# A change to a kernel

A Trainium2 kernel in raw Bass. Each change is traced through the code before it is run; then its result is given, and at the end why.

## The inputs

From the reference program:

~~~python
D_MODEL = 1024
BATCH = 1
SEQ = 256
DEPTH = 1
D_CONV = D_MODEL
CONV_WIDTH = 31
N_HEADS = 8
HEAD_DIM = 64
V_DIM = 2 * HEAD_DIM
ROT_DIM = HEAD_DIM // 4
ROPE_THETA = 500000.0
Q_BLOCK = 128
QK_W = N_HEADS * 2 * HEAD_DIM
V_W = N_HEADS * V_DIM
N_EXPERTS = 32
TOP_K = 4
D_FF = D_MODEL
SWIGLU_ALPHA = 1.702
SWIGLU_LIMIT = 7.0
EPS = 1e-6
IN_COLS = 2 * D_CONV + 2 * QK_W + V_W + 2 * D_MODEL
kernel_name = 'hybrid_conformer_diffattn_moe_block'
_drawn_inputs = setup_inputs
def setup_inputs(seed: int = 0) -> dict:
    key = jax.random.key(seed)
    ks = jax.random.split(key, 32)
    f32 = jnp.float32
    L = DEPTH
    def nrm(k, shape, scale):
        return jax.random.normal(k, shape, f32) * scale
    return {
        'x': nrm(ks[0], (BATCH, SEQ, D_MODEL), 1.0),
        'c': nrm(ks[1], (BATCH, D_MODEL), 1.0),
        'positions': (jnp.arange(SEQ, dtype=jnp.int32)[None, :]
                      + jax.random.randint(ks[2], (BATCH, 1), 0, 1024, dtype=jnp.int32)),
        'w_ada': nrm(ks[3], (L, D_MODEL, 6 * D_MODEL), 0.5 * D_MODEL ** -0.5),
        'b_ada': nrm(ks[4], (L, 6 * D_MODEL), 0.02),
        'norm1_g': 1.0 + nrm(ks[5], (L, D_MODEL), 0.1),
        'w_in': nrm(ks[6], (L, D_MODEL, IN_COLS), D_MODEL ** -0.5),
        'conv_w': nrm(ks[7], (L, CONV_WIDTH, D_CONV), CONV_WIDTH ** -0.5),
        'conv_b': nrm(ks[8], (L, D_CONV), 0.02),
        'conv_ln_g': 1.0 + nrm(ks[9], (L, D_CONV), 0.1),
        'conv_ln_b': nrm(ks[10], (L, D_CONV), 0.02),
        'w_conv_out': nrm(ks[11], (L, D_CONV, D_MODEL), D_CONV ** -0.5),
        'b_conv_out': nrm(ks[12], (L, D_MODEL), 0.02),
        'q_norm_g': 1.0 + nrm(ks[13], (L, HEAD_DIM), 0.1),
        'k_norm_g': 1.0 + nrm(ks[14], (L, HEAD_DIM), 0.1),
        'lambda_q1': nrm(ks[15], (L, HEAD_DIM), 0.1),
        'lambda_k1': nrm(ks[16], (L, HEAD_DIM), 0.1),
        'lambda_q2': nrm(ks[17], (L, HEAD_DIM), 0.1),
        'lambda_k2': nrm(ks[18], (L, HEAD_DIM), 0.1),
        'subln_g': 1.0 + nrm(ks[19], (L, V_DIM), 0.1),
        'w_attn_out': nrm(ks[20], (L, V_W, D_MODEL), V_W ** -0.5),
        'b_gate': nrm(ks[21], (L, 2 * D_MODEL), 0.02),
        'w_o': nrm(ks[22], (L, D_MODEL, D_MODEL), D_MODEL ** -0.5),
        'norm2_g': 1.0 + nrm(ks[23], (L, D_MODEL), 0.1),
        'w_router': nrm(ks[24], (L, D_MODEL, N_EXPERTS), D_MODEL ** -0.5),
        'b_router': nrm(ks[25], (L, N_EXPERTS), 0.01),
        'w_up': nrm(ks[26], (L, N_EXPERTS, D_MODEL, 2 * D_FF), D_MODEL ** -0.5),
        'b_up': nrm(ks[27], (L, N_EXPERTS, 2 * D_FF), 0.02),
        'w_down': nrm(ks[28], (L, N_EXPERTS, D_FF, D_MODEL), D_FF ** -0.5),
        'b_down': nrm(ks[29], (L, N_EXPERTS, D_MODEL), 0.02),
    }
def setup_inputs(seed=0):
    import zlib
    import numpy as np
    out = dict(_drawn_inputs(seed))
    spreads = {}
    factors = {'conv_b': 6.231,
     'conv_ln_g': 3.539,
     'conv_ln_b': 8.0,
     'b_conv_out': 6.887,
     'q_norm_g': 4.637,
     'k_norm_g': 5.349,
     'lambda_q1': 6.327,
     'lambda_k1': 8.0,
     'lambda_q2': 6.476,
     'lambda_k2': 8.0,
     'subln_g': 2.964,
     'b_gate': 8.0,
     'b_router': 4.571,
     'b_up': 8.0,
     'b_down': 8.0}
    for name, (base, spread) in spreads.items():
        noise = np.random.default_rng([zlib.crc32(name.encode()), seed]).standard_normal(out[name].shape)
        drawn = base * np.exp(spread * noise) if base else spread * noise
        out[name] = __import__('jax').numpy.asarray(drawn.astype(out[name].dtype))
    for name, factor in factors.items():
        out[name] = (out[name] * factor).astype(out[name].dtype)
    return out
~~~

## The kernel

This version passes the check below. Parts that the changes do not touch are left out, as marked.

~~~python
import math
from contextlib import ExitStack
import concourse.bass as bass
from concourse import mybir
F32 = mybir.dt.float32
BF16 = mybir.dt.bfloat16
I32 = mybir.dt.int32
U32 = mybir.dt.uint32
ALU = mybir.AluOpType
ACT = mybir.ActivationFunctionType
AX = mybir.AxisListType.X
P = 128
T = 256
TT = T // P
D = 1024
KD = D // P
NB = 512
HEADS = 8
HD = 64
VD = 128
ROT = 16
HALF = ROT // 2
THETA = 500000.0
TAPS = 31
PAD = TAPS - 1
EXPERTS = 32
TOPK = 4
SLOTS = 32
UCOLS = 64
GROUPS = P // SLOTS
CHUNKS = 6
EPS = 1e-6
PARTS = 5
MEAN_AT, VAR_AT = 2, 4
ALPHA = 1.702
LIMIT = 7.0
LAM_INIT = 0.2
SUBLN = 1.0 - LAM_INIT
BLOCKF = KD * NB
RING = 6
NSLOT = 11
GATE_SLOT, VALUE_SLOT, HEAD_SLOT, X_SLOT, SMALL_SLOT = 6, 7, 8, 9, 10
SLOT_ORDER = (0, VALUE_SLOT, 1, 2, 3, GATE_SLOT, 4, 5, HEAD_SLOT, X_SLOT, SMALL_SLOT)
MASKED = -1e30
UNROUTED = -4096.0
TWO_PI = 6.283185307179586
TWO_PI_HI = 6.28125
TWO_PI_MID = 0.0019350051879882812
TWO_PI_LO = 3.0199159819567e-07
ROUND = 12582912.0
PI_F = 3.1415925
def build(nc, x, c, positions, w_ada, b_ada, norm1_g, w_in, conv_w, conv_b, conv_ln_g, conv_ln_b,
# ... lines 53 to 55 left out
    with ctx:
        def sb(name, shape, dt=F32):
            return ctx.enter_context(nc.sbuf_tensor(name, shape, dt))
        def sem(name):
            return ctx.enter_context(nc.semaphore(name))
        W = sb("weights", [P, NSLOT * BLOCKF])
        def slot(i, a=0, b=BLOCKF):
            return W[:, BLOCKF * i + a:BLOCKF * i + b]
        buf_c = sb("buf_c", [P, TT, D])
        buf_d = sb("buf_d", [P, KD, T])
        u_conv = sb("u_conv", [P, KD, PAD + T])
        late = sb("late", [P, 3 * D // 2])
        ident = sb("ident", [P, P])
        unit_ends = sb("unit_ends", [1, EXPERTS], I32)
# ... lines 70 to 72 left out
        qkT = slot(HEAD_SLOT).rearrange("p (a h t) -> p a h t", a=2, h=HEADS)
        conv_acc = slot(X_SLOT, 0, 2 * D).rearrange("p (k t) -> p k t", k=KD)
        x_tok = slot(X_SLOT, 2 * D).rearrange("p (t d) -> p t d", t=TT)
        carved = 0
        def small(shape, dt=F32):
            nonlocal carved
            size = math.prod(shape[1:])
            width = (size + 1) // 2 if dt == BF16 else size
            flat = W[0:shape[0], BLOCKF * SMALL_SLOT + carved:BLOCKF * SMALL_SLOT + carved + width]
            carved += width
            assert carved <= BLOCKF
            flat = flat if dt == F32 else flat.bitcast(dt)
            if len(shape) == 2:
                return flat
            names = "abc"[:len(shape) - 1]
            return flat.rearrange(f"p ({' '.join(names)}) -> p {' '.join(names)}", **dict(zip(names, shape[1:])))
# ... lines 89 to 100 left out
        ada_bias = early[:, 0:3 * NB].rearrange("p (g n) -> p g n", g=3)
        convw_rows = early[0:TAPS, 4 * NB:6 * NB]
        col_rows = early[0:40, 6 * NB:6 * NB + P]
        lam_in = early[:, 3200:3456].rearrange("p (i e) -> p i e", i=4)
# ... lines 105 to 110 left out
        area_q = buf_d[:, :, :].rearrange("p a b -> p (a b)")
        area_k = u_conv[:, :, :].rearrange("p a b -> p (a b)")
        Cmb = area_q[:, 0:T]
        xgT = area_q[:, T:2 * T].rearrange("p (r s) -> p r s", r=2)
        act = area_q[:, 512:768]
        actT = area_q[:, 768:1024].rearrange("p (r s) -> p r s", r=2)
        xg = area_q[:, 1024:1280]
        combT, rankT, routedT = (area_q[0:EXPERTS, 512 + T * i:512 + T * i + T] for i in range(3))
        ubase = area_q[0:EXPERTS, 1280:1280 + UCOLS]
        u_end = area_q[0:3 * EXPERTS, 1344:1344 + UCOLS]
        oe = area_q[:, 1536:2048]
        pick = area_k[:, 0:TT * SLOTS].rearrange("p (t s) -> p t s", t=TT)
        pickw = area_k[:, 64:64 + TT * P].rearrange("p (t s) -> p t s", t=TT)
        lg = area_k[:, 320:384].rearrange("p (t e) -> p t e", t=TT)
        onehot = area_k[0:3 * EXPERTS, 384:384 + UCOLS]
        place_s = area_k[:, 448:448 + P].rearrange("p (g s) -> p g s", g=GROUPS)
        sel = area_k[0:3 * EXPERTS, 576:576 + SLOTS // 2].bitcast(BF16)
        glu = area_k[:, 592:848]
        comb4 = glu.rearrange("p (k e) -> p k e", e=EXPERTS)
        lin = area_k[:, 848:1104]
        sg = area_k[:, 1104:1360]
        upos = area_k[:, 1360:1488].rearrange("p (t u) -> p t u", t=TT)
        uwt = area_k[:, 1488:1616].rearrange("p (t u) -> p t u", t=TT)
        gate2 = area_k[:, 1616:1616 + NB]
        ebias = late[0:3 * EXPERTS, :].bitcast(BF16)
        ebias_f, ebias_r = area_k[0:3 * EXPERTS, 0:D], area_k[0:3 * EXPERTS, D:2 * D]
        modrow2 = late[:, 0:2 * NB].rearrange("p (a n) -> p a n", a=2)
        modrow = modrow2[:, 0, :]
        qk_junk = small([P, T])
        bias_f = v_tok[0:96, 0, 0:NB]
        bias_b = small([96, NB], BF16)
        bsel = small([96, 6, P], BF16)
        ln_std = small([P, T])
        identb = small([P, P], BF16)
        maskb = small([P, 3 * P], BF16)
        ones = small([P, P])
        wr = small([P, KD, EXPERTS])
        upper = small([P, TT, T])
        cT = small([P, KD])
        c_sig = small([P, KD])
        c_act = small([P, KD, 32])
        convw = small([P, KD, 32])
        cols = small([P, 40])
        mod1 = small([P, 2, KD])
        lam = small([P, 8])
        pos_i = small([P, TT], I32)
        pos_f = small([P, TT])
        inv_f = small([P, HALF])
        eps = small([P, 1])
        ssq = small([P, 16])
        rstd = small([P, 16])
        qk_ss = small([P, 2, 8])
        aT = small([P, 384])
# ... lines 164 to 170 left out
        topn = small([P, TT * TOPK])
        tw = small([P, TT * TOPK])
        tsum = small([P, TT])
        comb = small([P, TT, EXPERTS])
        routed = small([P, TT, EXPERTS])
        iota_e = small([P, UCOLS])
        iota_s = small([P, GROUPS, SLOTS])
        tri = small([EXPERTS, 2, 3, EXPERTS])
        ecol = small([3 * EXPERTS, 10])
        PS = [ctx.enter_context(nc.psum_tensor(f"bank{i}", [P, NB], F32)) for i in range(8)]
        UP, GX, DOWN, TR = PS[0], PS[1], PS[2], PS[3]
        Y = [[PS[4], PS[5]], [PS[6], PS[7]]]
        blk_full = [sem(f"blk_full{i}") for i in range(RING)]
        w_full = [sem(f"w_full{i}") for i in range(NSLOT)]
        chunk_used = [sem(f"chunk{j}_used") for j in range(CHUNKS)]
        in_c, in_x, in_rows, in_cols, in_small, in_bias, in_norm2, in_moe, in_rowsb, in_eb, in_rows2 = (
            sem(n) for n in ("in_c", "in_x", "in_rows", "in_cols", "in_small", "in_bias", "in_norm2", "in_moe", "in_rowsb",
                             "in_eb", "in_rows2"))
        made = sem("constants_made")
        zeroed = sem("bias_rows_zeroed")
        c_ready, ada_done, xT_done = (sem(n) for n in ("c_ready", "ada_done", "xT_done"))
        xn_ready, h1T_low, h1T_high = (sem(n) for n in ("xn_ready", "h1T_low", "h1T_high"))
        bank_full = [sem(f"bank_full{i}") for i in range(4)]
        bank_free = [sem(f"bank_free{i}") for i in range(4)]
        glu_sig, qk_ready, rope_ready, rope_arg = (sem(n) for n in ("glu_sig", "qk_ready", "rope_ready", "rope_arg"))
        act_step, dve_step, x_ssq = sem("act_step"), sem("dve_step"), sem("x_ssq")
        sc_full, s_max, exp_done, pa_ready, o_ready = (
            sem(n) for n in ("sc_full", "s_max", "exp_done", "pa_ready", "o_ready"))
        on_ready, lam_arg = (
            sem(n) for n in ("on_ready", "lam_arg"))
        conv_done, csq_ready, ln_ready, sw_sig, swish_ready = (
            sem(n) for n in ("conv_done", "csq_ready", "ln_ready", "sw_sig", "swish_ready"))
        gate_ready, mixed, x1_ready, h2_ready = (
            sem(n) for n in ("gate_ready", "mixed", "x1_ready", "h2_ready"))
        lg_ready, tw_ready, routed_ready, comb_ready, m_ready, oh_ready, units_ready = (
            sem(n) for n in ("lg_ready", "tw_ready", "routed_ready", "comb_ready", "m_ready",
                             "oh_ready", "units_ready"))
        mod_ready, ebias_ready, gate2_ready, bias_step, conv_sum = (
            sem(n) for n in ("mod_ready", "ebias_ready", "gate2_ready", "bias_step", "conv_sum"))
        pick_ready, pickw_ready, sel_ready, gathered, xs_ready, xt_done, xc_ready = (
            sem(n) for n in ("pick_ready", "pickw_ready", "sel_ready", "gathered", "xs_ready", "xt_done", "xc_ready"))
        glu_ready, sg_ready, act_ready, t_done, actT_ready, oe_ready, combined = (
            sem(n) for n in ("glu_ready", "sg_ready", "act_ready", "t_done", "actT_ready", "oe_ready", "combined"))
        UP_DONE, DOWN_DONE = chunk_used[3], chunk_used[5]
        out_left, out_right, stored, u_step = sem("out_left"), sem("out_right"), sem("stored"), sem("u_step")
        def block_of(w, col):
            return w[0, :, col:col + NB].rearrange("(k p) n -> p k n", p=P)
        def ada_block(col, i):
            return w_ada[0, :, col:col + 4 * NB].rearrange("(p k) n -> p k n", k=KD)[:, 2 * i:2 * i + 2, :]
# ... lines 220 to 239 left out
        SHIFT = (RING - len(blocks)) % RING
        def place(n):
            return (n + SHIFT) % RING
        def blk(n, k=KD):
            return W[:, place(n) * BLOCKF:(place(n) + 1) * BLOCKF].rearrange("p (k n) -> p k n", k=k)
        def parts_of(n):
            return 2 if CONV0 <= n < CONV0 + 4 else 1
        loads_before = [sum(parts_of(m) for m in range(n + 1) if place(m) == place(n)) for n in range(len(blocks))]
        used = {}
        def used_by(n, use):
            used[n] = (bank_full[use % 4], use // 4 + 1)
        def chunk_slot(e, j):
            return (CHUNKS * e + j) % NSLOT
        def chunk_landed(e, j):
            return 16 * ((CHUNKS * e + j) // NSLOT + 1)
        def wslot(e, j):
            return slot(SLOT_ORDER[chunk_slot(e, j)])
        def up_chunk(e, g):
            return wslot(e, g).rearrange("p (r n) -> p r n", r=2)
        def down_chunk(e, h):
            return wslot(e, 4 + h).rearrange("p (g r n) -> p g r n", g=2, r=2)
        order = [("mod1", 0), ("mod1T", 0), ("convwT", 0), ("colsT", 0)] + [("conv", i) for i in range(8)]
        order += [("ada", 0)] + [("qk", i) for i in range(8)]
        order += [("ada", 1)] + [("v", i) for i in range(4)] + [("qkT", i) for i in range(8)]
# ... lines 264 to 276 left out
        use_of = {what: n for n, what in enumerate(order)}
        M1_USE, MT1_USE, CWT_USE, CLT_USE = (use_of[n, 0] for n in ("mod1", "mod1T", "convwT", "colsT"))
        CONV_USE = use_of["conv", 0]
        QK_USE = use_of["qk", 0]
        V_USE = use_of["v", 0]
        QKT_USE = use_of["qkT", 0]
        ADA_USE = [use_of["ada", 0], use_of["ada", 1]]
        YC_USE = [use_of["y_conv", i] for i in range(4)]
        OT_USE = use_of["oT", 0]
        YA_USE = use_of["y_attn", 0]
        MT_USE = use_of["mixT", 0]
        WO_USE = use_of["w_o", 0]
        H2T_USE = [use_of["h2T", i] for i in range(4)]
        LG_USE = [use_of["logits", i] for i in range(TT)]
        RT_USE = use_of["routing", 0]
        TOT_USE = use_of["totals", 0]
        CNT_USE = use_of["counts", 0]
        END_USE = use_of["ends", 0]
        UN_USE = use_of["units", 0]
        MEAN_USE, VAR_USE = use_of["mean", 0], use_of["var", 0]
        def gate_use(h):
            return use_of["gate", h]
        def aT_use(h):
            return use_of["aT", h]
        def o_use(h):
            return use_of["o", h]
# ... lines 303 to 307 left out
        for i in range(4):
            used_by(CONV0 + i, CONV_USE + 2 * i + 1)
            used_by(QK0 + i, QK_USE + 2 * i + 1)
            used_by(GATE0 + i, gate_use(2 * i + 1))
# ... lines 312 to 317 left out
        def bank(use):
            return PS[use % 4]
        def full(eng, use):
            eng.wait_ge(bank_full[use % 4], use // 4 + 1)
        def fill(pe, use):
            if use >= 4:
                pe.wait_ge(bank_free[use % 4], use // 4)
        block = ctx.enter_context(nc.Block())
        @block.sync
        def _(sp):
            sp.dma_start(cT[:], c.rearrange("b (p k) -> p (b k)", k=KD)).then_inc(in_c, 16)
            for n, src in enumerate(blocks):
# ... lines 330 to 355 left out
                for half in range(parts_of(n)):
                    pair = parts_of(n) == 2
                    sp.dma_start(dst[:, :, T * half:T * half + T] if pair else dst,
                                 src[:, :, half, :] if pair else src).then_inc(blk_full[place(n)], 16)
            def load_chunk(e, j):
                if j < 4:
                    src = w_up[0, e, 2 * P * j:2 * P * j + 2 * P, :].rearrange("(p r) n -> p (r n)", r=2)
                    dst = wslot(e, j)
                else:
                    src = w_down[0, e, NB * (j - 4):NB * (j - 4) + NB, :].rearrange("(g p r) n -> p g (r n)", g=2, r=2)
                    dst = wslot(e, j).rearrange("p (g n) -> p g n", g=2)
                sp.dma_start(dst, src).then_inc(w_full[chunk_slot(e, j)], 16)
# ... lines 368 to 401 left out
        def _(pool):
            g = nc.gpsimd
            n = 0
            def step(ins):
                nonlocal n
                n += 1
                ins.then_inc(made, 1)
                pool.wait_ge(made, n)
            step(g.memset(ones[:], 1.0))
            step(g.affine_select(out=ident[:], in_=ones[:], pattern=[[-1, P]], base=0, channel_multiplier=1,
# ... lines 412 to 426 left out
            for q in range(3):
                step(g.affine_select(out=bsel[32 * q:32 * q + 32, :, :], in_=bsel[32 * q:32 * q + 32, :, :],
                                     pattern=[[-1, 6], [0, P]], base=0, channel_multiplier=1,
                                     compare_op=ALU.is_equal, fill=0.0))
            step(g.iota(iota_e[:], pattern=[[1, UCOLS]], base=0, channel_multiplier=0,
                        allow_small_or_imprecise_dtypes=True))
            step(g.iota(iota_s[:], pattern=[[0, GROUPS], [1, SLOTS]], base=0, channel_multiplier=0,
                        allow_small_or_imprecise_dtypes=True))
            for j in range(HALF):
                step(g.memset(inv_f[:, j:j + 1], float(THETA ** (-2.0 * j / ROT))))
            step(g.memset(u_conv[:, :, 0:PAD], 0.0))
            pool.wait_ge(in_rowsb, 16 * 6)
            m = 0
            def part(ins, sem_, n):
                ins.then_inc(sem_, 1)
                pool.wait_ge(sem_, n)
            def parts(dst, src, rest, sem_, n):
                part(g.tensor_copy(dst[0:96, :], src[0:96, :]), sem_, n + 1)
                part(g.tensor_tensor(rest[0:96, :], src[0:96, :], dst[0:96, :], ALU.subtract), sem_, n + 2)
                for q in (1, 2):
                    rows = slice(32 * q, 32 * q + 32)
                    part(g.tensor_copy(dst[rows, :], rest[rows, :]), sem_, n + 2 + q)
                part(g.tensor_tensor(dst[64:96, :], rest[64:96, :], dst[64:96, :], ALU.subtract), sem_, n + PARTS)
            parts(bias_b, bias_f, bias_f, bias_step, 0)
            for gi in range(2):
                pool.wait_ge(bank_free[ADA_USE[gi] % 4], ADA_USE[gi] // 4 + 1)
            pool.wait_ge(sc_full, HEADS)
            for gi in range(4):
                for q in range(4):
                    pool.dma_start(modb[32 * q:32 * q + 32, gi // 2:4:2, NB * (gi % 2):NB * (gi % 2) + NB],
                                   modrow2[32 * gi:32 * gi + 32, :, :]).then_inc(mod_ready, 16)
            pool.wait_ge(mod_ready, 16 * 16)
            pool.wait_ge(swish_ready, KD)
            for piece in range(3):
                src = b_up[0, :, D * piece:D * piece + D] if piece < 2 else b_down[0]
                dst = ebias[:, D * piece:D * piece + D]
                for q in range(3):
                    pool.dma_start(ebias_f[32 * q:32 * q + 32, :], src).then_inc(in_eb, 16)
                pool.wait_ge(in_eb, 48 * (piece + 1))
                parts(dst, ebias_f, ebias_r, ebias_ready, PARTS * piece)
        MADE = 1 + 1 + 1 + 1 + 2 + 1 + TT + (1 + 2) + (1 + 3) + 1 + 1 + HALF + 1
        @block.scalar
        def _(act_e):
            s = nc.scalar
            def load(dst, src, into):
                act_e.dma_start(dst, src).then_inc(into, 16)
            act_e.wait_ge(in_c, 16)
            s.activation(c_sig[:], cT[:], ACT.Sigmoid).then_inc(act_step, 1)
            act_e.wait_ge(zeroed, 1)
# ... lines 476 to 488 left out
            for k in range(4):
                s.activation(h1T[:, k, :], PS[4 + k // 2][:, T * (k % 2):T * (k % 2) + T], ACT.Identity,
                             scale=mod1[:, 1, k:k + 1], bias=mod1[:, 0, k:k + 1]).then_inc(h1T_low, 1)
            act_e.wait_ge(rope_arg, 1)
            s.activation(rope[:, 6:8, :, :].rearrange("p a t j -> p (a t j)"),
                         rope[:, 4:6, :, :].rearrange("p a t j -> p (a t j)"), ACT.Sin).then_inc(rope_ready, 1)
            act_e.wait_ge(lam_arg, 1)
            s.activation(lam[:, 2:4], lam[:, 0:2], ACT.Exp).then_inc(lam_arg, 1)
            for k in range(KD):
                full(act_e, CONV_USE + k)
                if k >= 2:
                    act_e.wait_ge(bank_free[(CONV_USE + k - 2) % 4], (CONV_USE + k - 2) // 4 + 1)
                s.activation(sg_conv[:, k % 2, :], bank(CONV_USE + k)[:, T:2 * T], ACT.Sigmoid).then_inc(glu_sig, 1)
            for i in range(8):
                full(act_e, QK_USE + i)
                if i:
                    act_e.wait_ge(qk_ready, 2 * i - 1)
                s.activation(qk_sq, bank(QK_USE + i)[:, :], ACT.Square).then_inc(glu_sig, 1)
                act_e.wait_ge(qk_ready, 2 * i + 1)
                s.activation(qk_ss[:, 1, :], qk_ss[:, 0, :], ACT.Sqrt, scale=1.0 / HD, bias=eps[:]).then_inc(glu_sig, 1)
            act_e.wait_ge(bias_step, PARTS)
            for i in range(4):
# ... lines 511 to 513 left out
            for i in range(8):
                full(act_e, QKT_USE + i)
                dst = (qT if i < 4 else kT)[:, 2 * (i % 4):2 * (i % 4) + 2, :]
                s.copy(dst, bank(QKT_USE + i)[:, :].rearrange("p (h t) -> p h t", h=2)).then_inc(
                    bank_free[(QKT_USE + i) % 4], 1)
            def keep_aT(h):
                use = aT_use(h)
                full(act_e, use)
                s.copy(aT[:], bank(use)[:, 0:384]).then_inc(bank_free[use % 4], 1)
            def attended(h):
                use = o_use(h)
                full(act_e, use)
                for tt in range(TT):
                    s.activation(qk_junk[:, P * tt:P * tt + P], bank(use)[:, P * tt:P * tt + P], ACT.Square,
                                 accum_out=ssq[:, tt * 8 + h:tt * 8 + h + 1]).then_inc(o_ready, 1)
            for h in range(HEADS):
# ... lines 530 to 544 left out
                if h == MEAN_AT + 1:
                    act_e.wait_ge(bank_free[MEAN_USE % 4], MEAN_USE // 4 + 1)
                    s.activation(u_conv[:, :, 0:T], conv_acc[:], ACT.Square).then_inc(csq_ready, 1)
                if h == VAR_AT:
                    full(act_e, VAR_USE)
                    s.activation(ln_std[:], bank(VAR_USE)[:, 0:T], ACT.Sqrt, scale=1.0 / D, bias=eps[:]).then_inc(
                        bank_free[VAR_USE % 4], 1)
                if h == VAR_AT + 1:
                    act_e.wait_ge(ln_ready, 1)
                    for k in range(KD):
                        s.activation(u_conv[:, k, 0:T], conv_acc[:, k, :], ACT.Sigmoid, scale=cols[:, 8 + k:9 + k],
                                     bias=cols[:, 16 + k:17 + k]).then_inc(sw_sig, 1)
            keep_aT(HEADS - 1)
            attended(HEADS - 1)
# ... lines 559 to 562 left out
            for i in range(4):
                full(act_e, OT_USE + i)
                s.activation(oT[:, 4 * (i % 2):4 * (i % 2) + 4, P * (i // 2):P * (i // 2) + P],
                             bank(OT_USE + i)[:, :].rearrange("p (k t) -> p k t", k=4), ACT.Copy,
                             scale=cols[:, 25:26]).then_inc(bank_free[(OT_USE + i) % 4], 1)
            for i in range(4):
                full(act_e, MT_USE + i)
# ... lines 570 to 607 left out
        def _(dve):
            v = nc.vector
            n = 0
            def step(ins):
                nonlocal n
                n += 1
                ins.then_inc(dve_step, 1)
                dve.wait_ge(dve_step, n)
            step(v.memset(eps[:], EPS))
            step(v.memset(bias_f, 0.0))
            step(v.memset(ada_bias[:, 0, :], 0.0))
            v.memset(col_rows, 0.0).then_inc(zeroed, 1)
            dve.wait_ge(act_step, 1)
            v.tensor_tensor(c_act[:], c_sig[:].unsqueeze(2).to_broadcast([P, KD, 32]),
                            cT[:].unsqueeze(2).to_broadcast([P, KD, 32]), ALU.mult).then_inc(c_ready, 1)
            dve.wait_ge(x_ssq, TT + 1)
            step(v.reciprocal(rstd[:, 0:TT], rstd[:, 0:TT]))
            for tt in range(TT):
                v.tensor_scalar(h1[:, tt, :], x_tok[:, tt, :], rstd[:, tt:tt + 1], None, ALU.mult).then_inc(xn_ready, 1)
            full(dve, CWT_USE)
            v.tensor_copy(convw[:, :, 0:TAPS], bank(CWT_USE)[:, 0:KD * TAPS].rearrange("p (k w) -> p k w", k=KD)).then_inc(
                bank_free[CWT_USE % 4], 1)
            full(dve, CLT_USE)
            step(v.tensor_copy(cols[:], bank(CLT_USE)[:, 0:40]))
            v.tensor_scalar(cols[:, 25:26], cols[:, 24:25], SUBLN, None, ALU.mult).then_inc(bank_free[CLT_USE % 4], 1)
            dve.wait_ge(in_rows, 16)
            full(dve, M1_USE)
            v.tensor_tensor(modrow, bank(M1_USE)[:, :], ada_bias[:, 0, :], ALU.add).then_inc(bank_free[M1_USE % 4], 1)
            full(dve, MT1_USE)
            mod1T = bank(MT1_USE)[:, :].rearrange("p (j i r) -> p i j r", j=4, i=4)
            halves = mod1[:, :, :].rearrange("p s (i j) -> p s i j", i=2)
            step(v.tensor_copy(halves[:, 0, :, :], mod1T[:, 0:2, :, 0]))
            v.scalar_tensor_tensor(halves[:, 1, :, :], mod1T[:, 2:4, :, 0], 1.0,
                                   cols[:, 32:40].rearrange("p (i j) -> p i j", i=2), ALU.add, ALU.mult).then_inc(
                                       bank_free[MT1_USE % 4], 1)
            dve.wait_ge(bank_free[MT1_USE % 4], MT1_USE // 4 + 1)
            dve.wait_ge(xT_done, 4)
            for k in range(4, KD):
                v.tensor_scalar(h1T[:, k, :], PS[4 + k // 2][:, T * (k % 2):T * (k % 2) + T], mod1[:, 1, k:k + 1],
                                mod1[:, 0, k:k + 1], ALU.mult, ALU.add).then_inc(h1T_high, 1)
            dve.wait_ge(in_small, 16 * 8)
            dve.wait_ge(made, MADE)
            step(v.tensor_copy(pos_f[:], pos_i[:]))
            ang = rope[:, 0, :, :]
            for tt in range(TT):
                step(v.tensor_scalar(rope[:, 0, tt, :], inv_f[:], pos_f[:, tt:tt + 1], None, ALU.mult))
            for k, (turn, add) in enumerate(((0.25, TWO_PI / 4), (0.0, 0.0))):
                r, t = rope[:, 4 + k, :, :], rope[:, 1, :, :]
                step(v.tensor_scalar(t, ang, 1.0 / TWO_PI, turn, ALU.mult, ALU.add))
                step(v.tensor_scalar(t, t, ROUND, None, ALU.add))
                step(v.tensor_scalar(t, t, -ROUND, None, ALU.add))
                step(v.scalar_tensor_tensor(r, t, -TWO_PI_HI, ang, ALU.mult, ALU.add))
                step(v.scalar_tensor_tensor(r, t, -TWO_PI_MID, r, ALU.mult, ALU.add))
                step(v.scalar_tensor_tensor(r, t, -TWO_PI_LO, r, ALU.mult, ALU.add))
                step(v.tensor_scalar(r, r, add, None, ALU.add))
                ins = v.tensor_scalar(r, r, PI_F, -PI_F, ALU.min, ALU.max)
                if k == 0:
                    step(ins)
                else:
                    ins.then_inc(rope_arg, 1)
            for i in range(2):
                step(v.tensor_tensor(lam_in[:, 2 * i, :], lam_in[:, 2 * i, :], lam_in[:, 2 * i + 1, :], ALU.mult))
                ins = v.tensor_reduce(lam[:, i:i + 1], lam_in[:, 2 * i, :], axis=AX, op=ALU.add)
                if i == 0:
                    step(ins)
                else:
                    ins.then_inc(lam_arg, 1)
            dve.wait_ge(lam_arg, 2)
            step(v.tensor_tensor(lam[:, 4:5], lam[:, 3:4], lam[:, 2:3], ALU.subtract))
            step(v.tensor_scalar(lam[:, 5:6], lam[:, 4:5], -LAM_INIT, None, ALU.add))
            def ada_row(gi):
                use = ADA_USE[gi]
                dve.wait_ge(in_rows2, 64)
                full(dve, use)
                v.tensor_tensor(modrow2[:, gi, :], bank(use)[:, :], ada_bias[:, 1 + gi, :], ALU.add).then_inc(bank_free[use % 4], 1)
            def glu_tile(k):
                use = CONV_USE + k
                dve.wait_ge(glu_sig, k + 1)
                v.tensor_tensor(u_conv[:, k, PAD:PAD + T], bank(use)[:, 0:T], sg_conv[:, k % 2, :],
                                ALU.mult).then_inc(bank_free[use % 4], 1)
            def conv(pair, w0, w1):
                nonlocal n
                tiles = (2 * pair, 2 * pair + 1)
                if w0 == 0:
                    for k in tiles:
                        dve.wait_ge(bank_free[(CONV_USE + k) % 4], (CONV_USE + k) // 4 + 1)
                for w in range(w0, w1):
                    for k in tiles:
                        acc = conv_acc[:, k, :]
                        if w == 0:
                            ins = v.tensor_scalar(acc, u_conv[:, k, 0:T], convw[:, k, 0:1], cols[:, k:k + 1], ALU.mult, ALU.add)
                        else:
                            dve.wait_ge(dve_step, n if w == w0 or (w == TAPS - 1 and k == tiles[1]) else n - 1)
                            ins = v.scalar_tensor_tensor(acc, u_conv[:, k, w:w + T], convw[:, k, w:w + 1], acc,
                                                         ALU.mult, ALU.add)
                        if w < TAPS - 1:
                            n += 1
                            ins.then_inc(dve_step, 1)
                        else:
                            ins.then_inc(conv_done, 1)
            glu_tile(0)
            glu_tile(1)
            conv(0, 0, 16)
            glu_tile(2)
            conv(0, 16, TAPS)
            glu_tile(3)
            glu_tile(4)
            conv(1, 0, 16)
            glu_tile(5)
            conv(1, 16, TAPS)
            glu_tile(6)
            glu_tile(7)
            ada_row(0)
            conv(2, 0, 16)
            dve.wait_ge(rope_ready, 1)
            for i in range(8):
                use = QK_USE + i
                tt, col, which = i % 2, NB * ((i // 2) % 2), i // 4
                dst = (q_tok, k_tok)[which][:, tt, col:col + NB].rearrange("p (g e) -> p g e", g=8)
                dve.wait_ge(glu_sig, KD + 2 * i + 1)
                v.tensor_reduce(qk_ss[:, 0, :], qk_sq.rearrange("p (g e) -> p g e", g=8), axis=AX,
                                op=ALU.add).then_inc(qk_ready, 1)
                dve.wait_ge(glu_sig, KD + 2 * i + 2)
                step(v.reciprocal(qk_ss[:, 1, :], qk_ss[:, 1, :]))
                v.tensor_tensor(dst, bank(use)[:, :].rearrange("p (g e) -> p g e", g=8),
                                qk_ss[:, 1, :].unsqueeze(2).to_broadcast([P, 8, HD]), ALU.mult).then_inc(bank_free[use % 4], 1)
                dve.wait_ge(bank_free[use % 4], use // 4 + 1)
                step(v.tensor_tensor(dst, dst, qk_g[:, which, :].unsqueeze(1).to_broadcast([P, 8, HD]), ALU.mult))
                cos = rope[:, 6, tt, :].unsqueeze(1).to_broadcast([P, 8, HALF])
                sin = rope[:, 7, tt, :].unsqueeze(1).to_broadcast([P, 8, HALF])
                x1, x2 = dst[:, :, 0:HALF], dst[:, :, HALF:ROT]
                v.tensor_tensor(rot[:, 0, :, :], x1, cos, ALU.mult)
                v.tensor_tensor(rot[:, 1, :, :], x2, sin, ALU.mult)
                v.tensor_tensor(rot[:, 2, :, :], x2, cos, ALU.mult)
                step(v.tensor_tensor(rot[:, 3, :, :], x1, sin, ALU.mult))
                v.tensor_tensor(x1, rot[:, 0, :, :], rot[:, 1, :, :], ALU.subtract)
                v.tensor_tensor(x2, rot[:, 2, :, :], rot[:, 3, :, :], ALU.add).then_inc(qk_ready, 1)
                if i == 0:
                    conv(2, 16, TAPS)
                if i >= 3:
                    conv(3, 4 * (i - 3), 4 * (i - 2))
            ada_row(1)
            def keep_o(h):
                use = o_use(h)
                if h == 0:
                    full(dve, QKT_USE + 7)
                dve.wait_ge(o_ready, 2 * h + 2)
                v.tensor_copy(o_tok[:, :, VD * h:VD * h + VD],
                              bank(use)[:, 0:2 * VD].rearrange("p (t e) -> p t e", t=2)).then_inc(bank_free[use % 4], 1)
            def swish(k):
                dve.wait_ge(sw_sig, k + 1)
                step(v.tensor_scalar(conv_acc[:, k, :], conv_acc[:, k, :], cols[:, 8 + k:9 + k], cols[:, 16 + k:17 + k],
                                     ALU.mult, ALU.add))
                v.tensor_tensor(conv_acc[:, k, :], conv_acc[:, k, :], u_conv[:, k, 0:T], ALU.mult).then_inc(swish_ready, 1)
            for h in range(HEADS):
                par = h % 2
                dve.wait_ge(sc_full, h + 1)
                for blk_q, (a, b) in enumerate(((0, P), (P, 3 * P))):
                    for part in range(2):
                        at = 2 * blk_q + part
                        ins = v.tensor_reduce(smax[:, par, at:at + 1], PS[4 + 2 * par + part][:, a:b], axis=AX, op=ALU.max)
                step(ins)
                v.tensor_scalar(smax[:, par, :], smax[:, par, :], -(HD ** -0.5), None, ALU.mult).then_inc(s_max, 1)
                if h < 2:
                    conv(3, (20, 26)[h], (26, TAPS)[h])
                dve.wait_ge(exp_done, 4 * h + 4)
                step(v.reciprocal(srec[:], ssum[:, par, :]))
                step(v.tensor_scalar(srec[:].rearrange("p (b c) -> p b c", c=2)[:, :, 1],
                                     srec[:].rearrange("p (b c) -> p b c", c=2)[:, :, 1], lam[:, 5:6], None, ALU.mult))
                if h:
                    full(dve, aT_use(h - 1))
                for blk_q, (a, b) in enumerate(((0, P), (P, 3 * P))):
                    step(v.tensor_scalar(pa[:, a:b], pr[:, par, 0, a:b], srec[:, 2 * blk_q:2 * blk_q + 1], None, ALU.mult))
                    ins = v.scalar_tensor_tensor(pa[:, a:b], pr[:, par, 1, a:b], srec[:, 2 * blk_q + 1:2 * blk_q + 2],
                                                 pa[:, a:b], ALU.mult, ALU.add)
                ins.then_inc(pa_ready, 1)
                if h:
                    keep_o(h - 1)
                if h == MEAN_AT:
                    full(dve, MEAN_USE)
                    v.scalar_tensor_tensor(conv_acc[:], bank(MEAN_USE)[:, 0:T].unsqueeze(1).to_broadcast([P, KD, T]),
                                           -1.0 / D, conv_acc[:], ALU.mult, ALU.add).then_inc(bank_free[MEAN_USE % 4], 1)
                if h == MEAN_AT - 1:
                    dve.wait_ge(conv_done, KD)
                    v.tensor_reduce(ln_std[:], conv_acc[:].rearrange("p k t -> p t k"), axis=AX,
                                    op=ALU.add).then_inc(conv_sum, 1)
                if h == VAR_AT - 1:
                    dve.wait_ge(csq_ready, 1)
                    v.tensor_reduce(ln_std[:], u_conv[:, :, 0:T].rearrange("p k t -> p t k"), axis=AX,
                                    op=ALU.add).then_inc(conv_sum, 1)
                if h == VAR_AT:
                    dve.wait_ge(bank_free[VAR_USE % 4], VAR_USE // 4 + 1)
                    step(v.reciprocal(ln_std[:], ln_std[:]))
                    v.tensor_tensor(conv_acc[:], conv_acc[:], ln_std[:].unsqueeze(1).to_broadcast([P, KD, T]),
                                    ALU.mult).then_inc(ln_ready, 1)
                if VAR_AT < h <= VAR_AT + 2:
# ... lines 804 to 828 left out
            for tt in range(TT):
                for half in range(2):
                    cs = slice(NB * half, NB * half + NB)
                    use = WO_USE + 2 * tt + half
                    full(dve, use)
                    gated = conv_acc[:, 2 * half:2 * half + 2, :].rearrange("p a t -> p (a t)")
                    v.tensor_tensor(gated, bank(use)[:, :], modb[:, 0, cs], ALU.mult).then_inc(bank_free[use % 4], 1)
                    dve.wait_ge(bank_free[use % 4], use // 4 + 1)
# ... lines 837 to 876 left out
            for k in range(1, T // SLOTS):
                ins = v.scalar_tensor_tensor(ecol[e, 1:2], ecol[e, 0:1], float(SLOTS * k), ecol[e, 1:2], ALU.is_gt, ALU.add)
                if k < T // SLOTS - 1:
                    step(ins)
                else:
                    ins.then_inc(m_ready, 1)
            full(dve, END_USE)
            step(v.tensor_copy(unit_ends[:], bank(END_USE)[0:1, 32:32 + EXPERTS]))
            v.tensor_copy(ecol[:, 3:5], bank(END_USE)[0:3 * EXPERTS, 0:2]).then_inc(bank_free[END_USE % 4], 1)
            dve.wait_ge(bank_free[END_USE % 4], END_USE // 4 + 1)
            step(v.tensor_scalar(u_end, iota_e[0:3 * EXPERTS, :], ecol[:, 3:4], None, ALU.is_ge))
            step(v.scalar_tensor_tensor(onehot[:], iota_e[0:3 * EXPERTS, :], ecol[:, 4:5], u_end, ALU.is_ge, ALU.subtract))
            step(v.tensor_scalar(ubase, iota_e[e, :], ecol[e, 4:5], -float(SLOTS), ALU.subtract, ALU.mult))
# ... lines 890 to 894 left out
            dve.wait_ge(bank_free[CNT_USE % 4], CNT_USE // 4 + 1)
            v.tensor_scalar(rankT[:], rankT[:], UNROUTED, None, ALU.add).then_inc(oh_ready, 1)
            full(dve, UN_USE)
            b = bank(UN_USE)
# ... lines 899 to 901 left out
            def make_pick(u):
                for tt in range(TT):
                    ins = v.tensor_scalar(pick[:, tt, :], place_s[:, 0, :], upos[:, tt, bass.ds(u, 1)], None, ALU.is_equal)
                ins.then_inc(pick_ready, 1)
            def make_sel(u):
                v.tensor_copy(sel, onehot[:, bass.ds(u, 1)].to_broadcast([3 * EXPERTS, SLOTS])).then_inc(sel_ready, 1)
# ... lines 908 to 913 left out
            PER_UNIT = 2
            with dve.Fori(0, count) as u:
                def link(ins, k):
                    ins.then_inc(u_step, 1)
                    dve.wait_ge(u_step, u * PER_UNIT + k)
# ... lines 919 to 926 left out
                pairs = UP[:, :].rearrange("p (f two) -> p f two", two=2)
                v.tensor_scalar(glu, pairs[:, :, 0], LIMIT, None, ALU.min).then_inc(glu_ready, 1)
                link(v.tensor_scalar(lin, pairs[:, :, 1], LIMIT, -LIMIT, ALU.min, ALU.max), 1)
                dve.wait_ge(glu_ready, u + 1)
# ... lines 931 to 941 left out
        def _(pe):
            t = nc.tensor
            def wait_block(n):
                pe.wait_ge(blk_full[place(n)], 16 * loads_before[n])
            def ada_rows(use, n0, i):
                wait_block(n0 + i)
                for k in (2 * i, 2 * i + 1):
                    for gi in range(4):
                        ins = t.matmul(bank(use)[32 * gi:32 * gi + 32, :], c_act[:, k, :], blk(n0 + i, 2)[:, k % 2, NB * gi:NB * gi + NB],
                                       start=(k == 0), stop=(k == KD - 1))
                ins.then_inc(*((ada_done, 1) if i < 3 else (bank_full[use % 4], 1)))
            pe.wait_ge(c_ready, 1)
            for i in range(3):
# ... lines 955 to 957 left out
            for k in range(KD):
                ins = t.transpose(bank(CWT_USE)[:, TAPS * k:TAPS * k + TAPS], convw_rows[:, P * k:P * k + P], ident[0:TAPS, 0:TAPS])
            ins.then_inc(bank_full[CWT_USE % 4], 1)
            t.transpose(bank(CLT_USE)[:, 0:40], col_rows[:, :], ident[0:40, 0:40]).then_inc(bank_full[CLT_USE % 4], 1)
            pe.wait_ge(xn_ready, TT)
            for k in range(KD):
# ... lines 964 to 974 left out
            for k in range(KD):
                use, n0 = CONV_USE + k, CONV0 + k // 2
                fill(pe, use)
                if k % 2 == 0:
# ... lines 979 to 984 left out
                ins.then_inc(bank_full[use % 4], 1)
            def proj(use, lhsT, tt, n, bias=None):
                fill(pe, use)
                if bias is not None:
                    t.matmul(bank(use)[:, :], bsel[:, bias, :], bias_b[:], start=True, stop=False)
                for k in range(KD):
                    ins = t.matmul(bank(use)[:, :], lhsT[:, k, P * tt:P * tt + P], blk(n)[:, k, :],
                                   start=(k == 0 and bias is None), stop=(k == KD - 1))
                ins.then_inc(bank_full[use % 4], 1)
# ... lines 994 to 1007 left out
            for i in range(8):
# ... lines 1009 to 1011 left out
                col = 2 * (i % 4)
                pe.wait_ge(qk_ready, 16 if i >= 4 else 8)
                for hh in range(2):
                    for tt in range(TT):
# ... lines 1016 to 1021 left out
            def turn(h):
                use = aT_use(h)
                fill(pe, use)
                pe.wait_ge(pa_ready, h + 1)
                for k in range(3):
                    ins = t.transpose(bank(use)[:, P * k:P * k + P], pa[:, P * k:P * k + P], ident[:])
                ins.then_inc(bank_full[use % 4], 1)
            def attend(h):
                use = aT_use(h)
                fill(pe, o_use(h))
                pe.wait_ge(bank_free[use % 4], use // 4 + 1)
                vh = v_tok[:, :, VD * h:VD * h + VD]
                use = o_use(h)
                o = bank(use)
                t.matmul(o[:, 0:VD], aT[:, 0:P], vh[:, 0, :], start=True, stop=True)
                t.matmul(o[:, VD:2 * VD], aT[:, P:2 * P], vh[:, 0, :], start=True, stop=False)
                t.matmul(o[:, VD:2 * VD], aT[:, 2 * P:3 * P], vh[:, 1, :], start=False, stop=True).then_inc(
                    bank_full[use % 4], 1)
# ... lines 1040 to 1077 left out
            def conv_out(i):
                if i % 2 == 0:
                    wait_block(COUT0 + i // 2)
                proj(YC_USE[i], conv_acc, i % 2, COUT0 + i // 2, 4 + i // 2)
# ... lines 1082 to 1178 left out
            def gather():
                for tt in range(TT):
                    for g in range(GROUPS):
                        ins = t.matmul(GX[SLOTS * g:SLOTS * g + SLOTS, 0:T], pick[:, tt, :], h2[:, tt, T * g:T * g + T],
                                       start=(tt == 0), stop=(tt == TT - 1))
                ins.then_inc(gathered, 1)
            def transpose_halves(bank_, at, src):
                for r in range(2):
                    ins = t.transpose(bank_[:, at + P * r:at + P * r + P], src.rearrange("p (c r) -> p r c", r=2)[:, r, :], ident[:])
                return ins
            def combine(done=None):
                for tt in range(TT):
                    for i in range(2):
                        rows = slice(P // 2 * i, P // 2 * i + P // 2)
                        ins = t.matmul(Y[tt][i][:, :], Cmb[rows, P * tt:P * tt + P], oe[rows, :], start=False, stop=True,
                                       skip_group_check=True)
                        if done is not None:
                            ins.then_inc(done, 1)
            def bias_rows(bank_, groups, col):
                for n_, g in enumerate(groups):
                    t.matmul(bank_[SLOTS * g:SLOTS * g + SLOTS, :], sel, ebias[:, col + NB * n_:col + NB * n_ + NB],
                             start=True, stop=False)
# ... lines 1201 to 1251 left out
_INS = ['x', 'c', 'positions', 'w_ada', 'b_ada', 'norm1_g', 'w_in', 'conv_w', 'conv_b', 'conv_ln_g', 'conv_ln_b',
        'w_conv_out', 'b_conv_out', 'q_norm_g', 'k_norm_g', 'lambda_q1', 'lambda_k1', 'lambda_q2', 'lambda_k2',
        'subln_g', 'w_attn_out', 'b_gate', 'w_o', 'norm2_g', 'w_router', 'b_router', 'w_up', 'b_up', 'w_down', 'b_down']
def kernel(**inputs):
# ... lines 1256 to 1260 left out
    for name in _INS:
        a = _np.ascontiguousarray(inputs[name])
        arrays[f"in_{name}"] = a
        args.append(nc.dram_tensor(f"in_{name}", a.shape, mybir.dt.from_np(a.dtype), kind="ExternalInput").ap())
    args.append(nc.dram_tensor("out_0", (1, T, D), F32, kind="ExternalOutput").ap())
# ... lines 1266 to 1269 left out
~~~

## The check

Each version is built for the chip and then run in the instruction-level simulator with its race detector on. The run must end, and the outputs must be finite and agree with the reference within bounds. A version can fail by a data race, a semaphore race, a deadlock, NaN or inf, wrong values, a read of memory that it has not written, or a refusal by the build. The simulator fills memory that was never written with NaN and refuses most reads of bytes that still belong to an earlier tile.

## Change 1, to the kernel above

~~~diff
--- before.py
+++ after.py
@@ -136,6 +136,7 @@
         ebias_f, ebias_r = area_k[0:3 * EXPERTS, 0:D], area_k[0:3 * EXPERTS, D:2 * D]
         modrow2 = late[:, 0:2 * NB].rearrange("p (a n) -> p a n", a=2)
         modrow = modrow2[:, 0, :]
+        scaled = late[:, 2 * NB:3 * NB].rearrange("p (a t) -> p a t", a=2)
         qk_junk = small([P, T])
         bias_f = v_tok[0:96, 0, 0:NB]
         bias_b = small([96, NB], BF16)
@@ -192,7 +193,8 @@
         xn_ready, h1T_low, h1T_high = (sem(n) for n in ("xn_ready", "h1T_low", "h1T_high"))
         bank_full = [sem(f"bank_full{i}") for i in range(4)]
         bank_free = [sem(f"bank_free{i}") for i in range(4)]
-        glu_sig, qk_ready, rope_ready, rope_arg = (sem(n) for n in ("glu_sig", "qk_ready", "rope_ready", "rope_arg"))
+        glu_sig, qk_ready, rope_ready, rope_arg, pool_tap, cols_ready = (
+            sem(n) for n in ("glu_sig", "qk_ready", "rope_ready", "rope_arg", "pool_tap", "cols_ready"))
         act_step, dve_step, x_ssq = sem("act_step"), sem("dve_step"), sem("x_ssq")
         sc_full, s_max, exp_done, pa_ready, o_ready = (
             sem(n) for n in ("sc_full", "s_max", "exp_done", "pa_ready", "o_ready"))
@@ -448,6 +450,30 @@
                     part(g.tensor_copy(dst[rows, :], rest[rows, :]), sem_, n + 2 + q)
                 part(g.tensor_tensor(dst[64:96, :], rest[64:96, :], dst[64:96, :], ALU.subtract), sem_, n + PARTS)
             parts(bias_b, bias_f, bias_f, bias_step, 0)
+            for k in (KD - 2, KD - 1):
+                freed_at = CONV_USE + k
+                pool.wait_ge(bank_free[freed_at % 4], freed_at // 4 + 1)
+            pool.wait_ge(cols_ready, 1)
+            taken = 0
+            def tap_step(ins):
+                nonlocal taken
+                taken += 1
+                ins.then_inc(pool_tap, 1)
+            for k in (KD - 2, KD - 1):
+                g.tensor_scalar(conv_acc[:, k, :], u_conv[:, k, 0:T], convw[:, k, 0:1], cols[:, k:k + 1], ALU.mult, ALU.add)
+            for w in range(1, TAPS):
+                for k in (KD - 2, KD - 1):
+                    if w > 1:
+                        pool.wait_ge(pool_tap, taken)
+                    tap_step(g.tensor_scalar(scaled[:, k % 2, :], u_conv[:, k, w:w + T], convw[:, k, w:w + 1], None, ALU.mult))
+                for k in (KD - 2, KD - 1):
+                    acc = conv_acc[:, k, :]
+                    pool.wait_ge(pool_tap, taken)
+                    ins = g.tensor_tensor(acc, acc, scaled[:, k % 2, :], ALU.add)
+                    if w < TAPS - 1:
+                        tap_step(ins)
+                    else:
+                        ins.then_inc(conv_done, 1)
             for gi in range(2):
                 pool.wait_ge(bank_free[ADA_USE[gi] % 4], ADA_USE[gi] // 4 + 1)
             pool.wait_ge(sc_full, HEADS)
@@ -629,7 +655,8 @@
                 bank_free[CWT_USE % 4], 1)
             full(dve, CLT_USE)
             step(v.tensor_copy(cols[:], bank(CLT_USE)[:, 0:40]))
-            v.tensor_scalar(cols[:, 25:26], cols[:, 24:25], SUBLN, None, ALU.mult).then_inc(bank_free[CLT_USE % 4], 1)
+            step(v.tensor_scalar(cols[:, 25:26], cols[:, 24:25], SUBLN, None, ALU.mult))
+            v.tensor_copy(cols[:, 26:27], cols[:, 24:25]).then_inc(cols_ready, 1)
             dve.wait_ge(in_rows, 16)
             full(dve, M1_USE)
             v.tensor_tensor(modrow, bank(M1_USE)[:, :], ada_bias[:, 0, :], ALU.add).then_inc(bank_free[M1_USE % 4], 1)
@@ -744,8 +771,6 @@
                 v.tensor_tensor(x2, rot[:, 2, :, :], rot[:, 3, :, :], ALU.add).then_inc(qk_ready, 1)
                 if i == 0:
                     conv(2, 16, TAPS)
-                if i >= 3:
-                    conv(3, 4 * (i - 3), 4 * (i - 2))
             ada_row(1)
             def keep_o(h):
                 use = o_use(h)
@@ -768,8 +793,6 @@
                         ins = v.tensor_reduce(smax[:, par, at:at + 1], PS[4 + 2 * par + part][:, a:b], axis=AX, op=ALU.max)
                 step(ins)
                 v.tensor_scalar(smax[:, par, :], smax[:, par, :], -(HD ** -0.5), None, ALU.mult).then_inc(s_max, 1)
-                if h < 2:
-                    conv(3, (20, 26)[h], (26, TAPS)[h])
                 dve.wait_ge(exp_done, 4 * h + 4)
                 step(v.reciprocal(srec[:], ssum[:, par, :]))
                 step(v.tensor_scalar(srec[:].rearrange("p (b c) -> p b c", c=2)[:, :, 1],
~~~

### Trace

1. The diff, hunk by hunk.
 - A new view `scaled = late[:, 2 * NB:3 * NB]`, shape [P, 2, T].
 - Two new semaphores, `pool_tap` and `cols_ready`.
 - Pool: after `parts(bias_b, ...)` it waits for two `bank_free` values and for `cols_ready`. It then runs 31 taps of the depthwise conv for k = 6 and 7, reading `u_conv`, `convw` and `cols`, writing `conv_acc` and `scaled`, and incrementing `pool_tap` and finally `conv_done`.
 - DVE, set-up: the `cols[:, 25:26]` instruction becomes a `step`, and a copy of column 24 into column 26 increments `cols_ready`.
 - DVE, q/k loop: `conv(3, 4*(i-3), 4*(i-2))` is removed.
 - DVE, head loop: `conv(3, ...)` for h < 2 is removed.

2. The new view. `late` has 3 * 1024 // 2 = 1536 columns and `scaled` takes 1024 to 1535, so it is in bounds. `modrow2` takes 0 to 1023, so the two are disjoint. `ebias` covers all of `late` on 96 rows, but the Pool writes it after its own tap loop, behind `mod_ready` and `swish_ready`. Each `scaled[:, k % 2, :]` is written by the first tap instruction of its own w before it is read. Aliases of `late` in left-out lines cannot be seen here.

3. The operands. Every new Pool instruction works in SBUF on fp32 with `[P, 1]` scalars. The Trainium skill (GPSIMD Engine Reference) forbids PSUM to this engine, and none of these operands is in PSUM. The shapes [P, T] agree.

4. The tap loop, run by hand.
 - w = 0 issues two `tensor_scalar` into `conv_acc` with no increment.
 - w = 1: k = 6 and 7 write `scaled` 0 and 1, and `taken` becomes 2. The add for k = 6 waits for 2, and `taken` becomes 3. The add for k = 7 waits for 3, and `taken` becomes 4.
 - w = 2: waits for 4, and so on, with 4 per tap.
 - w = 30: the scale instructions take the count to 118 (29 * 4 + 2), and both adds increment `conv_done`.
 Is the w = 0 result complete before the w = 1 add reads it? The wait is on later Pool instructions, and each core serves only its own partitions in each instruction, in order on that core. By that account core k reads only what core k wrote, so the cross-core hazard does not arise. How the race detector treats the unsignalled write is not settled by the printed lines, so a small doubt remains.

5. The `conv_done` count. `conv(0)`, `conv(1)` and `conv(2)` give 2 each, 6 in all, and the Pool gives 2. `dve.wait_ge(conv_done, KD)` asks for 8, so it closes. With `conv(3)` gone, its `bank_free` waits for tiles 6 and 7 go too; the Pool has the same two. `n` in `step` counts only instructions actually issued, so `dve_step` stays consistent.

6. Are `convw` and `cols` complete before the Pool reads them? `convw` is copied on DVE before `step(v.tensor_copy(cols...))`, whose wait the DVE passes before it issues the instruction carrying `cols_ready`. The copy into column 26 reads column 24, which that same step covers. DVE's queue is strict FIFO. This closes.

7. What the set-up hunk removed. The old line ended in `.then_inc(bank_free[CLT_USE % 4], 1)`. The new lines are `step(...)`, which increments `dve_step`, and the copy, which increments `cols_ready`. Who else reports bank(CLT_USE) free?
 - `order` starts with mod1 = 0, mod1T = 1, convwT = 2, colsT = 3, then conv i = 4 + i. So `CLT_USE` = 3, bank 3, `bank_free[3]`.
 - Other printed increments on early uses: `CWT_USE` = 2 gives `bank_free[2]`, `M1_USE` = 0 gives `bank_free[0]`, and `MT1_USE` = 1 gives `bank_free[1]`.
 - Nothing is left for `bank_free[3]` until use 7. That is conv tile 3, whose `glu_tile(3)` increments it after reading bank 3.

8. Who needs it. In the PE conv loop, `fill(pe, use)` for k = 3 has use = 7, so it runs `pe.wait_ge(bank_free[3], 1)`. Trips before it:
 - k = 0: use 4 waits `bank_free[0]` >= 1, met by modrow.
 - k = 1: use 5 waits `bank_free[1]` >= 1, met by the mod1 copy.
 - k = 2: use 6 waits `bank_free[2]` >= 1, met by the convw copy.
 - k = 3: `bank_free[3]` is 0.

9. Can the increment come from use 7 itself? `glu_tile(3)` on DVE waits `glu_sig` >= 4. ACT makes the fourth `glu_sig` only after `full(act_e, CONV_USE + 3)`, that is `bank_full[3]` >= 2. The PE raises that to 2 only with the conv k = 3 matmuls, which stand behind the blocked `fill`. The cycle is PE to ACT to DVE to PE. DVE reaches it after `glu_tile(2)` and `conv(0, 16, TAPS)`. Could a left-out line raise `bank_free[3]`? The passing version's counts make use 3 contribute exactly one, and the removed text was that one. The diff shows no replacement.

10. The others stuck behind it. The Pool waits `bank_free[2]` >= 3 (use 10) and `bank_free[3]` >= 3 (use 11), neither reachable, so none of its new tap instructions ever runs. The doubt of step 4 therefore cannot show first. SP's weight ring stalls with the PE.

11. Weighing. The tap loop, `scaled`, and the `conv_done` total hold up on the printed lines. The lost increment on `bank_free[3]` stops the PE at conv tile 3 on every schedule, before the new Pool work starts. The forecast is a hang, with PE, ACT, DVE and Pool all waiting.

Verdict before the run: it deadlocks (chance of passing: 2 in 100).

### Result

The version deadlocked.

~~~text
DeadlockException: Deadlock detected!
simulate(): machine quiescent with 42 timeline(s) still parked — deadlock:
  core 0 I-1221: parked on SemWait { wait: SyncWait { sync_type: semaphore, id: 145, ant_name: Some("bank_full3"), wait_mode: sem_ge_imm, wait_value: Some(2), wait_reg: None }, receive_overhead_ns: 4 }
  core 0 I-1707: parked on SemWait { wait: SyncWait { sync_type: semaphore, id: 150, ant_name: Some("glu_sig"), wait_mode: sem_ge_imm, wait_value: Some(4), wait_reg: None }, receive_overhead_ns: 7 }
  core 0 I-2669: parked on SemWait { wait: SyncWait { sync_type: semaphore, id: 149, ant_name: Some("bank_free3"), wait_mode: sem_ge_imm, wait_value: Some(1), wait_reg: None }, receive_overhead_ns: 29 }
[cut]
~~~

## Trying a fix

Steps 7 to 9 found this fault. `bank_free3` at 1 is the PE's `fill` for use 7, `bank_full3` at 2 is ACT's `full`, and `glu_sig` at 4 is DVE's `glu_tile(3)`. The message is cut after these three. The column 25 instruction must again report bank 3 free.

~~~diff
--- before.py
+++ after.py
@@ -656,5 +656,5 @@
             full(dve, CLT_USE)
             step(v.tensor_copy(cols[:], bank(CLT_USE)[:, 0:40]))
-            step(v.tensor_scalar(cols[:, 25:26], cols[:, 24:25], SUBLN, None, ALU.mult))
+            v.tensor_scalar(cols[:, 25:26], cols[:, 24:25], SUBLN, None, ALU.mult).then_inc(bank_free[CLT_USE % 4], 1)
             v.tensor_copy(cols[:, 26:27], cols[:, 24:25]).then_inc(cols_ready, 1)
             dve.wait_ge(in_rows, 16)
~~~

The restored increment follows the completed copy out of bank 3, so `fill` for use 7 can pass, and later `bank_free[3]` counts are whole again. `cols_ready` still follows the complete `cols` copy, and `step` counts itself. The Pool taps now run for the first time: the unsignalled w = 0 writes and an unseen alias of `late` columns 1024 to 1535 are the remaining risks. The `conv_done` total is 8, so passing is more likely than not. Chance of passing: 72 in 100.

The patched version passed the check.

The run confirms that the one restored increment cures the deadlock, and that the Pool taps pass the check; the patched version was not run on a chip. It keeps the whole tap move and adds no wait; only the DVE wait after the column 25 write goes. "The column 25 instruction must again report bank 3 free" is too strong: the column 26 copy could carry that increment, with `cols_ready` on column 25.

## Why change 1 failed

The deciding rule comes from the code: `fill` needs one release for each earlier use of the bank, so every use that a later use of the bank follows owes exactly one increment of its `bank_free`. Before the change the column 25 instruction paid that of `CLT_USE`, behind the `step` that had completed the copy out of the bank. A chip would hang too, since the Trainium skill (Debugging Trainium Hangs) names unsatisfiable semaphore waits as a cause; not run there.

The trace in hindsight. The forecast was right. Step 7 decided it by finding the release that the hunk removed; steps 8 and 9 gave the waits that the message prints. The recount of 118 in step 4 and of 8 in step 5 holds.

Step 10's "SP's weight ring stalls with the PE" rests on left-out lines. Step 2 left aliases of `late` open, and step 4 left open the unsignalled w = 0 write. The patched version keeps both the view and the tap loop, so the checker accepts them; on a chip they were not run. The trace named no second fault, and the run showed none.

To carry over. When an edit rewrites or splits an instruction that carried a `then_inc`, name the semaphore it fed and check that some remaining instruction still supplies that count without itself depending on the wait that needs it, here the `fill` of the bank's next use.
